# A change to a kernel

A Trainium2 kernel in Tile. Each change is traced through the code before it is run; then its result is given, and at the end why.

## The inputs

From the reference program:

~~~python
D_MODEL = 2048
BATCH = 1
SEQ = 256
DEPTH = 2
HEAD_DIM = 128
ROPE_THETA = 10000.0
EPS = 1e-6
NEG = -1e30
BLOCK = 128
CONV_CH = D_MODEL // 2
CONV_WIDTH = 31
NSA_Q_HEADS = (D_MODEL // 2) // HEAD_DIM
NSA_KV_GROUPS = 2
NSA_CMP_LEN = 32
NSA_CMP_STRIDE = 16
NSA_CMP_HIDDEN = 256
NSA_SEL_LEN = 64
NSA_TOPK = 8
NSA_WINDOW = 256
NSA_SEL_QBLOCK = 64
NSA_FORCE = 1e6
SWA_Q_HEADS = (D_MODEL // 2) // HEAD_DIM
SWA_KV_HEADS = 2
SWA_WINDOW = 128
GMLP_CH = D_MODEL // 2
GMLP_GROUPS = GMLP_CH // HEAD_DIM
GMLP_CHUNK = 128
D_FF = 11 * D_MODEL // 4
FFN_CONV_WIDTH = 3
N_EVEN = (DEPTH + 1) // 2
N_ODD = DEPTH // 2
NSA_KV_W = NSA_KV_GROUPS * HEAD_DIM
SWA_KV_W = SWA_KV_HEADS * HEAD_DIM
EVEN_SPLITS = (2 * CONV_CH, NSA_Q_HEADS * HEAD_DIM) + (NSA_KV_W,) * 6 + (3 * NSA_Q_HEADS,)
ODD_SPLITS = (SWA_Q_HEADS * HEAD_DIM, SWA_KV_W, SWA_KV_W, 2 * GMLP_CH)
EVEN_IN = sum(EVEN_SPLITS)
ODD_IN = sum(ODD_SPLITS)
EVEN_MIX = CONV_CH + NSA_Q_HEADS * HEAD_DIM
~~~

The reference program's inputs, by name, type and shape:

~~~text
x: float32 [1, 256, 2048]
c: float32 [1, 2048]
positions: int32 [1, 256]
ada_w: float32 [2, 2048, 12288]
ada_b: float32 [2, 12288]
norm_g: float32 [2, 2, 2048]
ffn_w_up: float32 [2, 2048, 11264]
ffn_conv_w: float32 [2, 3, 11264]
ffn_conv_b: float32 [2, 11264]
ffn_w_down: float32 [2, 5632, 2048]
ev_w_in: float32 [1, 2048, 4632]
ev_w_out: float32 [1, 2048, 2048]
ev_conv_w: float32 [1, 31, 1024]
ev_conv_b: float32 [1, 1024]
ev_conv_ln_g: float32 [1, 1024]
ev_conv_ln_b: float32 [1, 1024]
ev_q_norm: float32 [1, 128]
ev_k_norm: float32 [1, 3, 128]
ev_cmp_k_pos: float32 [1, 32, 128]
ev_cmp_k_w1: float32 [1, 4096, 256]
ev_cmp_k_w2: float32 [1, 256, 128]
ev_cmp_v_pos: float32 [1, 32, 128]
ev_cmp_v_w1: float32 [1, 4096, 256]
ev_cmp_v_w2: float32 [1, 256, 128]
od_w_in: float32 [1, 2048, 3584]
od_w_out: float32 [1, 2048, 2048]
od_q_norm: float32 [1, 128]
od_k_norm: float32 [1, 128]
od_sinks: float32 [1, 8]
od_gmlp_ln_g: float32 [1, 1024]
od_gmlp_ln_b: float32 [1, 1024]
od_gmlp_w_s: float32 [1, 8, 128, 128]
od_gmlp_b_s: float32 [1, 8, 128]
~~~

## The kernel

This version passes the check below. Parts that the changes do not touch are left out, as marked.

~~~python
from contextlib import ExitStack
import concourse.bass as bass
import concourse.tile as tile
from concourse import mybir
from concourse.masks import make_identity
from concourse._compat import with_exitstack
F32 = mybir.dt.float32
F32R = mybir.dt.float32r
I32 = mybir.dt.int32
AF = mybir.ActivationFunctionType
ALU = mybir.AluOpType
AX = mybir.AxisListType
ENG = mybir.EngineType
P = 128
D = 2048
T = 256
NT = 2
KD = D // P
FF = 5632
KF = FF // P
NQ = 4
QK = KF // NQ
FIRST = 7
FIRST_U = 6
HEADS = 8
NC = 15
L = 32
EPS = 1e-6
NEG = -1e30
SCALE = 128.0 ** -0.5
RAW = 2048
PIECE = 1024
TWO_PI = 6.283185307179586
C1 = 6.28125
C2 = 0.0019350051879882812
C3 = 3.0199159819572e-07
MAGIC = 12582912.0
AHEAD = 2
ADA_BUFS = 6
LOADS = 2
NRAW = 3
NSPLIT = 3
TAPS_ACT = 10
TAPS_LAST = 9
PER = 4
CAP = 4.0
LEAD = 4
STATS = 3
SPREAD = 2
ADA_O = 0.0
LO_A = 0.25
ADA_A = 0.25
CONV_A = 0
CONV_1 = 0.7
CONV_2 = 2.0
CONV_3 = 1.2
CONV_OUT = 4
PRE = 5
SP = (7, 10)
LO_0 = 0.0
LO_1 = 0.25
LO_2 = 0.25
LO_3 = 0.25
LO_T = 0.25
ADA_T = 0.4
LO_F = 0.25
ADA_1 = 0.5
ADA_2 = 0.5
ADA_3 = 0.6
ADA_F0S = 0.45
ADA_F0U = 0.42
ADA_F0D = 0.22
ADA_L1 = 0.0
# ... lines 74 to 80 stand in the diff
        self.loads, self.pieces = [], []
        self.raw, self.parts = {}, {}
        self.nload = self.nsplit = self.taken = 0
        self.debt, self.share = 0.0, 0.0
    def want(self, src, nk, w, cuts=None, split=True):
        k0 = 0
        while k0 < nk:
            n = min(nk - k0, RAW // w)
            c = cuts
            if c is None:
                parts = -(-n // (PIECE // w))
                c = [(n * (u + 1) // parts - n * u // parts) * w for u in range(parts)]
            self.loads.append((src[:, k0 * w:(k0 + n) * w], n * w))
            o = 0
            for m in c:
                self.pieces.append((len(self.loads) - 1, o, m, split))
                o += m
            k0 += n
    def want_raw(self, src, n):
        self.loads.append((src, n))
        self.pieces.append((len(self.loads) - 1, 0, n, False))
    def load_to(self, i):
        while self.nload <= min(i, len(self.loads) - 1):
            src, n = self.loads[self.nload]
            raw = self.pool.tile([P, RAW], F32, tag="raw", name="raw", bufs=NRAW)
            self.nc.sync.dma_start(raw[:, :n], src)
            self.raw[self.nload] = raw
            self.nload += 1
    def split_to(self, i):
        nc = self.nc
        while self.nsplit <= min(i, len(self.pieces) - 1):
            load, o, n, split = self.pieces[self.nsplit]
            self.load_to(load + (LOADS if split else 1))
            raw = self.raw[load][:, o:o + n]
            if split:
                hi = self.pool.tile([P, PIECE], F32R, tag="whi", name="whi", bufs=NSPLIT)
                lo = self.pool.tile([P, PIECE], F32R, tag="wlo", name="wlo", bufs=NSPLIT)
                nc.scalar.activation(hi[:, :n], raw, AF.Copy)
                self.debt += self.share * n
                eng = nc.vector
                if self.debt > 0:
                    self.debt -= n
                    eng = nc.gpsimd
                eng.tensor_sub(lo[:, :n], raw, hi[:, :n].bitcast(F32))
                self.parts[self.nsplit] = (hi, lo)
            else:
                self.parts[self.nsplit] = raw
            self.nsplit += 1
    def take(self):
        i = self.taken
        self.split_to(i + AHEAD)
        self.taken += 1
        return self.parts.pop(i), self.pieces[i][2]
@with_exitstack
def trunk(ctx, tc, a, out):
    nc = tc.nc
    V, S, G, PE = nc.vector, nc.scalar, nc.gpsimd, nc.tensor
    ctx.enter_context(tc.manual_schedule(engines={ENG.PE, ENG.DVE, ENG.Activation, ENG.Pool}))
    const = ctx.enter_context(tc.tile_pool(name="const", bufs=1))
    wp = ctx.enter_context(tc.tile_pool(name="wp", bufs=3))
    hm = ctx.enter_context(tc.tile_pool(name="hm", bufs=12))
    sm = ctx.enter_context(tc.tile_pool(name="sm", bufs=2))
    psum = ctx.enter_context(tc.tile_pool(name="psum", bufs=8, space=bass.MemoryType.PSUM))
    def bank():
        return psum.tile([P, 512], F32, tag="bank", name="bank")
    cc = const.tile([P, 3, P], F32, name="cc")
    sn = const.tile([P, 3, P], F32, name="sn")
    cB = const.tile([P, D], F32, name="cB")
    xT = const.tile([P, KD, T], F32, name="xT")
    adab = const.tile([P, 192], F32, name="adab")
    normg = const.tile([P, 4, KD], F32, name="normg")
    posi = const.tile([P, 3], I32, name="posi")
    inv = const.tile([P, 64], F32, name="inv")
    mod = const.tile([P, 2, 96], F32, name="mod")
    ident = const.tile([P, P], F32, name="ident")
    onesm = const.tile([P, P], F32, name="onesm")
    W = Weights(nc, wp)
    def want_out(i):
        for b in range(SP[i] + PRE):
            W.want(a[f"out1_{i}"][b], 8, P, split=i > 0)
# ... lines 161 to 180 left out
    def want_pairs(c0, c1):
        for c in range(c0, c1):
# ... lines 183 to 198 left out
    for k in range(KD // 2):
        W.want(a["od_u1"][k], 2, FIRST_U * P, split=False)
# ... lines 201 to 205 left out
    for c in range(8 - FIRST_U):
# ... lines 207 to 216 left out
    def ada_load(n):
        while len(loaded) < n and queue:
# ... lines 219 to 227 left out
    def ada():
# ... lines 229 to 233 left out
        V.tensor_tensor_reduce(w, w, cB, 1.0, adab[:, i * 96 + j:i * 96 + j + 1], ALU.mult, ALU.add, m)
        done.add((i, j))
        ada_load(source[1])
    def modulation(i, j):
        while (i, j) not in done:
# ... lines 239 to 257 left out
    def tick():
        credit["jobs"] = min(credit["jobs"] + rate["jobs"], CAP)
        while jobs and credit["jobs"] >= 1:
# ... lines 261 to 266 left out
    hooks, beside = [], []
    def hook():
        for q in (hooks, beside):
            f = q.pop(0) if q else None
            if f:
                f()
    def take():
        w = W.take()
        advance()
        hook()
        tick()
        return w
    def drain():
        while steps or waiting:
            advance()
    def flush():
        drain()
        while jobs:
# ... lines 285 to 288 left out
    def mm_t(o, w, s_, x, start, stop):
        if isinstance(w, tuple):
            hi, lo = w
            PE.matmul(o, hi[:, s_], x[:, 0], start=start, stop=False)
            PE.matmul(o, hi[:, s_], x[:, 1], start=False, stop=False)
            PE.matmul(o, lo[:, s_], x[:, 0], start=False, stop=stop)
        else:
            PE.matmul(o, w[:, s_], x, start=start, stop=stop)
    def mm_n(o, w, s_, x, start, stop):
        for t in range(NT):
            ts_ = slice(t * P, (t + 1) * P)
            if isinstance(w, tuple):
                hi, lo = w
                PE.matmul(o[t], x[:, 0, ts_], hi[:, s_], start=start, stop=False)
                PE.matmul(o[t], x[:, 0, ts_], lo[:, s_], start=False, stop=False)
                PE.matmul(o[t], x[:, 1, ts_], hi[:, s_], start=False, stop=stop)
            else:
                PE.matmul(o[t], x[:, ts_], w[:, s_], start=start, stop=stop)
    def run_t(o, act, kts, start=True, stop=True):
        n = 0
        while n < len(kts):
# ... lines 310 to 314 left out
    def proj_t(act, nk=KD):
        o = bank()[:, :T]
        run_t(o, act, range(nk))
        return o
    def proj_n(width, act, at=None):
        o = [bank()[:, :width] for _ in range(NT)]
        kt = 0
        while kt < KD:
# ... lines 323 to 330 left out
    def rsqrt(v, n, pr=P):
# ... lines 332 to 334 left out
        V.tensor_scalar(ti, v.bitcast(I32), 1, None, op0=ALU.logical_shift_right)
        V.tensor_scalar(y.bitcast(I32), ti, -1.0, float(0x5F3759DF), op0=ALU.mult, op1=ALU.add)
        for _ in range(3):
            V.tensor_tensor(t, y, y, op=ALU.mult)
            V.scalar_tensor_tensor(t, v, -0.5, t, op0=ALU.mult, op1=ALU.mult)
            V.scalar_tensor_tensor(y, t, 1.5, y, op0=ALU.add, op1=ALU.mult)
        return y
    def broadcast(dst, col):
        dg = sm.tile([P, P], F32, tag="diag", name="diag")
        V.tensor_scalar(dg, ident, col, None, op0=ALU.mult)
        PE.matmul(dst, onesm, dg, start=True, stop=True)
    ssq = {}
    def square_in(kt):
# ... lines 348 to 351 left out
        def add():
# ... lines 353 to 356 left out
        return [square, add]
    def token_rstd():
        pt = bank()
        for t in range(NT):
            PE.matmul(pt[:, t:t + 1], ssq[0][:, t * P:(t + 1) * P], onesm[:, 0:1], start=True, stop=True)
        v = sm.tile([P, NT], F32, tag="rv", name="rv")
        V.tensor_scalar(v, pt[:, :NT], 1.0 / D, EPS, op0=ALU.mult, op1=ALU.add)
        return rsqrt(v, NT)
    def on_all(r):
        p = bank()
# ... lines 367 to 371 left out
    class Modulated:
# ... lines 373 to 378 left out
        def gain(self, kt):
# ... lines 380 to 382 left out
            if kt not in self.known:
                self.known.add(kt)
                V.scalar_tensor_tensor(gs, sc, 1.0, normg[:, 2 * self.i + self.which, kt:kt + 1], op0=ALU.add,
                                       op1=ALU.mult)
            return gs, sh
        def raw(self, kt):
            while self.nraw <= min(kt + 1, KD - 1):
# ... lines 390 to 398 left out
        def outer(self, n):
            first = [bank()[:, :T + 1] for _ in range(n)]
            r = None
            ada_rate, rate["ada"] = rate["ada"], ADA_O
            for kt in range(KD):
                x = self.raw(kt)
                w, _ = take()
                if kt == STATS:
                    drain()
# ... lines 408 to 441 left out
        def __call__(self, kt):
            while self.n <= min(kt + 1, KD - 1) and self.n < KD:
# ... lines 444 to 446 left out
            while len(self.open) > self.n - 1 - kt:
                self.end()
            return self.tiles[kt // 2][:, kt % 2]
    def add_into_x(o, kt, i, gate, then, *before):
        g = modulation(i, gate * 16 + kt)
        fs = [lambda: V.scalar_tensor_tensor(xT[:, kt], o, g, xT[:, kt], op0=ALU.mult, op1=ALU.add)]
        waiting.append([*before, *fs, *then])
    def out_first(i, mix, first, finish, ready, ada_rate):
# ... lines 455 to 458 left out
        for b in range(SP[i]):
            o = bank()[:, :T]
# ... lines 461 to 463 left out
        pre = [bank()[:, :T] for _ in range(PRE)]
        for b in range(PRE):
            run_t(pre[b], mix, half1, True, False)
            if b == PRE - 1 - LEAD:
                hooks.extend(finish)
        while hooks:
            hook()
# ... lines 471 to 481 left out
    def out_rest(i, then, mix, half2, parts):
        for b in range(PRE, KD):
# ... lines 484 to 486 left out
            if u < SP[i]:
                o = bank()[:, :T]
# ... lines 489 to 501 left out
    def rope(w, n, nh, tab):
        pr = n.shape[0]
        w = w[:pr, :nh]
        G.tensor_tensor(w[:, :, :64], n[:, :, 64:], sn[:pr, tab:tab + 1, :64].to_broadcast([pr, nh, 64]), op=ALU.mult)
        G.tensor_tensor(w[:, :, 64:], n[:, :, :64], sn[:pr, tab:tab + 1, 64:].to_broadcast([pr, nh, 64]), op=ALU.mult)
        def rest():
            V.tensor_tensor(n, n, cc[:pr, tab:tab + 1].to_broadcast([pr, nh, P]), op=ALU.mult)
            V.tensor_tensor(n, n, w, op=ALU.add)
        return rest
    def transposed(n, nh):
        p = bank()
        for j in range(nh):
            PE.transpose(p[:, j * P:(j + 1) * P], n[:, j], ident)
# ... lines 515 to 529 left out
    def ffn(i, rest, last, split, up, down):
        with tc.tile_pool(name=f"ffn{i}", bufs=2) as fp:
# ... lines 532 to 537 left out
            def conv(o, jj, ab):
# ... lines 539 to 541 left out
                V.scalar_tensor_tensor(y[:, 1:], o[:, :T - 1], w[:, 1:2], y[:, 1:], op0=ALU.mult, op1=ALU.add)
                V.scalar_tensor_tensor(y[:, 2:], o[:, :T - 2], w[:, 0:1], y[:, 2:], op0=ALU.mult, op1=ALU.add)
# ... lines 544 to 553 left out
            def gated(k, q):
                if k == QK - 1:
                    drain()
# ... lines 557 to 564 left out
            cols = fp.tile([P, FIRST], F32, name="cols", bufs=1)
            for b in range(FIRST):
                u = fp.tile([P, T], F32, tag="u", name="u", bufs=FIRST)
                def norm(b=b, u=u):
                    V.tensor_copy(cols[:, b:b + 1], first[b][:, T:T + 1])
                    V.tensor_tensor(u, first[b][:, :T], h.bc, op=ALU.mult)
                def shift(b=b, u=u):
                    S.activation(u, u, AF.Identity, bias=cols[:, b:b + 1])
# ... lines 573 to 595 left out
            if last:
                drain()
# ... lines 598 to 613 left out
    nc.sync.dma_start(inv, a["inv"].partition_broadcast(P))
    V.memset(onesm, 1.0)
    make_identity(nc, ident)
    for u in range(4):
        p = bank()
        PE.matmul(p, onesm[0:1, :], crow[0:1, u * 512:(u + 1) * 512], start=True, stop=True)
# ... lines 620 to 625 left out
    def tables():
# ... lines 627 to 634 left out
        for shift, dst, bias in ((0.25, cc, TWO_PI / 4), (0.0, sn, 0.0)):
            r = dst[:, :, 64:]
            G.tensor_scalar(k, ang, 1.0 / TWO_PI, shift, op0=ALU.mult, op1=ALU.add)
            G.tensor_scalar(k, k, MAGIC, MAGIC, op0=ALU.add, op1=ALU.subtract)
            for n, c in enumerate((C1, C2, C3)):
                G.tensor_scalar(m, k, -c, None, op0=ALU.mult)
                G.tensor_tensor(r, m, r if n else ang, op=ALU.add)
                yield
            G.tensor_scalar(r, r, bias, 3.1415925, op0=ALU.add, op1=ALU.min)
# ... lines 644 to 648 left out
    oc = [bank()[:, :T] for _ in range(2)]
    ok = [bank() for _ in range(NT)]
    oq = [[bank() for _ in range(NT)] for _ in range(2)]
# ... lines 652 to 671 left out
    with tc.tile_pool(name="l0", bufs=2) as lp:
        gains = lp.tile([P, 2, 271], F32, tag="sc1", name="gains", bufs=3).rearrange("p a b -> p (a b)")
        gains = gains[:, :512].rearrange("p (a b) -> p a b", b=P)
        nc.sync.dma_start(gains.rearrange("p a b -> p (a b)"), a["gains"][:, :512].partition_broadcast(P))
# ... lines 676 to 699 left out
        def windows(kv, g, o):
# ... lines 701 to 704 left out
            def add(half):
                V.tensor_tensor(
                    ab[kv][:, 16 * half:16 * half + 16, g],
                    z[:, 16 * half:16 * half + 16 * NC].rearrange("p (n l) -> p l n", l=16),
                    pe[:, kv, 16 * half:16 * half + 16].unsqueeze(2).to_broadcast([P, 16, NC]), op=ALU.add)
            return lambda: (add(0), add(1))
        def hidden(kv):
            hid = bank()[:2 * NC, :256]
            for u4 in range(4):
                raw, _ = take()
                for u in range(8):
                    l = u4 * 8 + u
                    PE.matmul(hid, ab[kv][:, l].rearrange("p a b -> p (a b)"), raw[:, u * 256:(u + 1) * 256],
                              start=l == 0, stop=l == L - 1)
            return hid
        def compressed(kv, hid, then):
            hs = lp.tile([2 * NC, 256], F32, tag="k1", name="hs", bufs=4)
            hT = lp.tile([P, 2, 2 * NC], F32, tag="hT", name="hT", bufs=1)
            def silu():
                S.activation(hs, hid, AF.Tanh, scale=0.5)
                V.tensor_scalar(hs, hs, 1.0, None, op0=ALU.add)
                V.scalar_tensor_tensor(hs, hs, 0.5, hid, op0=ALU.mult, op1=ALU.mult)
            def turn():
                p = bank()
                for u in range(2):
                    PE.transpose(p[:, u * 2 * NC:(u + 1) * 2 * NC], hs[:, u * P:(u + 1) * P], ident[:2 * NC, :2 * NC])
                S.activation(hT, p[:, :4 * NC].rearrange("p (a b) -> p a b", a=2), AF.Copy)
            def second():
                kc = bank()
                for g in range(2):
                    for u in range(2):
                        PE.matmul(kc[:NC, g * P:(g + 1) * P], hT[:, u, g * NC:(g + 1) * NC],
# ... lines 737 to 755 left out
        def taps(o):
            c = len(ys)
            while c > 1 and c - 2 not in tapped:
                jobs.pop(0)()
            xp = xps[c % 2]
            V.scalar_tensor_tensor(xp[:, 30:], glu.pop(0), 1.0, o, op0=ALU.add, op1=ALU.mult)
# ... lines 762 to 769 left out
            def job(n):
# ... lines 771 to 776 left out
                for j in vecs[n * PER:(n + 1) * PER]:
                    w = cvw[:, c, j:j + 1]
                    d = (y, ye)[(j - n_act) % 2]
                    if j == n_act:
                        V.tensor_scalar(d, xp[:, j:j + T], w, cvw[:, c, 31:32], op0=ALU.mult, op1=ALU.add)
                    elif j == n_act + 1:
                        V.tensor_scalar(d, xp[:, j:j + T], w, None, op0=ALU.mult)
                    else:
                        V.scalar_tensor_tensor(d, xp[:, j:j + T], w, d, op0=ALU.mult, op1=ALU.add)
                if n == njobs - 1:
                    tapped.add(c)
# ... lines 788 to 808 left out
        def mean():
            mu = bank()
            PE.matmul(mu[:, :T], onesm, norm["s"], start=True, stop=True)
# ... lines 812 to 828 left out
        def layer_stats():
            s, s2 = norm["s"], norm["s2"]
            pt = bank()
            for t in range(NT):
                ts_ = slice(t * P, (t + 1) * P)
                PE.matmul(pt[:, t:t + 1], s[:, ts_], onesm[:, 0:1], start=True, stop=True)
                PE.matmul(pt[:, 2 + t:3 + t], s2[:, ts_], onesm[:, 0:1], start=True, stop=True)
# ... lines 836 to 839 left out
            V.scalar_tensor_tensor(v_, mz[:, 1], EPS, v_, op0=ALU.add, op1=ALU.subtract)
# ... lines 841 to 843 left out
        def layer_scale():
            norm["bc"] = bank()
# ... lines 846 to 858 left out
        def squares(i):
            for u in (2 * i, 2 * i + 1):
                head_squares(zs[u], 4, s24[:, u])
        def roots():
            flat = s24.rearrange("p a b -> p (a b)")
            V.tensor_scalar(flat, flat, 1.0 / P, EPS, op0=ALU.mult, op1=ALU.add)
# ... lines 865 to 867 left out
        def scaled(i):
# ... lines 869 to 875 left out
        def roped_rest():
            while later:
                later.pop(0)()
        def roped(i):
# ... lines 880 to 890 left out
        hooks.append(lambda: (squares(0), adds[0]()))
        hooks.append(lambda: (squares(1), adds[1]()))
        hooks.append(lambda: (squares(2), masks()))
        hooks.append(roots)
        hooks.append(lambda: scaled(0))
        hooks.append(lambda: (scaled(1), roped(0)))
        hooks.append(lambda: (scaled(2), roped_rest()))
        hooks.append(lambda: roped(1))
        hooks.append(lambda: (turned_in(0), roped_rest()))
        hooks.append(lambda: roped(2))
        hooks.append(lambda: (turned_in(1), roped_rest()))
        hooks.append(None)
        hooks.append(lambda: turned_in(2))
# ... lines 904 to 914 left out
        def gates():
            g_ = gate.rearrange("p t h b -> p t (h b)")
            S.activation(g_, vn[:, :, 256:280], AF.Tanh, scale=0.5)
            V.tensor_scalar(g_, g_, 1.0, None, op0=ALU.add)
# ... lines 919 to 921 left out
        hooks.append(None)
        hooks.append(gates)
        for g in range(2):
            o = proj_t(h)
            defer(lambda g=g, o=o: hooks.append(windows(1, g, o)))
        key = {}
        def key_norm(kc):
            s2 = sm.tile([P, 4], F32, tag="nrs", name="nrs")[:NC, :2]
            head_squares(kc, 2, s2)
            V.tensor_scalar(s2, s2, 1.0 / P, EPS, op0=ALU.mult, op1=ALU.add)
# ... lines 932 to 934 left out
        def key_turn():
            p = bank()
            for g in range(2):
                PE.transpose(p[:, g * NC:(g + 1) * NC], key["n"][:, g], ident[:NC, :NC])
# ... lines 939 to 942 left out
        hooks += compressed(0, hidden(0), key_norm)
# ... lines 944 to 946 left out
        hooks.append(key_rope)
        hooks.append(roped_rest)
        hooks.append(key_turn)
# ... lines 950 to 952 left out
        hooks += rest
# ... lines 954 to 956 left out
        def scores(hd):
# ... lines 958 to 960 left out
            for t in range(NT):
                lhs = q[:, hd % 4, t * P:(t + 1) * P]
                s1 = bank()
                PE.matmul(s1[:, :271], lhs, KT[:, g, :271], start=True, stop=True)
                out_.append(s1)
            s2 = bank()
            PE.matmul(s2[:, :256], lhs, KT[:, g, 271:], start=True, stop=True)
            return (*out_, s2)
        def weights(banks):
            parts = []
            for t in range(NT):
# ... lines 972 to 975 left out
                if t == 0:
                    V.tensor_tensor(sc, s1[:, :271], cm, op=ALU.add)
                else:
                    S.activation(sc[:, :256], s1[:, :256], AF.Copy)
                    V.tensor_tensor(sc[:, 256:271], s1[:, 256:271], va, op=ALU.add)
                    V.tensor_tensor(sc2[:, 1, :256], banks[2][:, :256], cm[:, :256], op=ALU.add)
                both = sc2[:, :, :256].rearrange("p t (b k) -> p b t k", b=2)
                cmp_ = sc[:, 256:271]
                V.tensor_reduce(nm[:, 0:1], cmp_, axis=AX.X, op=ALU.max, negate=True)
                V.tensor_reduce(nm[:, 1:3], both, axis=AX.XY, op=ALU.max, negate=True)
# ... lines 986 to 996 left out
                V.reciprocal(su, su)
                V.tensor_tensor(su, su, gate[:, t, hd], op=ALU.mult)
                V.scalar_tensor_tensor(cmp_, cmp_, su[:, 0:1], vm[:, t], op0=ALU.mult, op1=ALU.mult)
        def weighted(parts):
            for both, cmp_, su, _ in parts:
                for b in range(2):
                    S.activation(both[:, b], both[:, b], AF.Copy, scale=su[:, 1 + b:2 + b])
        def turn(parts):
            o, ps = bank(), [bank(), bank()]
            for t, (both, cmp_, _, _) in enumerate(parts):
                for kt in range(t + 1):
                    for b in range(2):
                        PE.transpose(ps[t][:, (2 * kt + b) * P:(2 * kt + b + 1) * P], both[:, b, kt], ident)
                PE.transpose(o[:NC, (2 + t) * P:(3 + t) * P], cmp_, ident)
            pT = lp.tile([P, 6, P], F32, tag="pT", name="pT", bufs=1)
            pC = lp.tile([NC, T], F32, tag="pC", name="pC", bufs=1)
            V.tensor_copy(pT[:, 2:].rearrange("p a b -> p (a b)"), ps[1])
            S.activation(pT[:, :2].rearrange("p a b -> p (a b)"), ps[0][:, :256], AF.Copy)
            S.activation(pC, o[:NC, 2 * P:], AF.Copy)
            return o, pT, pC
        def outputs(hd, o, pT, pC):
            g = hd // 4
            PE.matmul(o[:, :T], vcn[:, g], pC, start=True, stop=False)
            for t in range(NT):
                for kt in range(t + 1):
                    for b in range(2):
                        PE.matmul(o[:, t * P:(t + 1) * P], vblk(kt, b, g), pT[:, 2 * t + 2 * kt + b],
                                  start=False, stop=t == 1 and kt == 1 and b == 1)
            defer(lambda: S.activation(mix(8 + hd), o[:, :T], AF.Copy))
        prob = {}
        def stage_a(hd):
            if hd < HEADS:
                banks = scores(hd)
            if 0 <= hd - 2 < HEADS:
                prob[hd - 2] = turn(prob[hd - 2])
            if hd < HEADS:
                prob[hd] = weights(banks)
            if 0 <= hd - 1 < HEADS:
                weigh(hd - 1, prob[hd - 1])
        def stage_b(hd):
            if 0 <= hd - 2 < HEADS:
                outputs(hd - 2, *prob.pop(hd - 2))
            if hd < HEADS:
                exps(prob[hd])
            if 0 <= hd - 1 < HEADS:
                weighted(prob[hd - 1])
        rate.update(ada=ADA_3, jobs=CONV_3)
        W.share = LO_3
        fill()
        for hd in range(HEADS + 2):
            hooks.append(lambda hd=hd: stage_a(hd))
            hooks.append(lambda hd=hd: stage_b(hd))
        for _ in range(9):
            fill()
        while hooks:
            hook()
        rate.update(ada=ADA_T, jobs=CONV_OUT)
        W.share = LO_T
        def finish():
            flush()
            centre(7)
        def ready(c):
            drain()
            if c < 6:
                normed(c + 2)
            if c < 7:
                activated(c + 1)
        drain()
        rest = out_first(0, mix, 1, [finish, None, layer_stats, layer_scale, lambda: normed(0),
                                      lambda: (normed(1), activated(0))], ready, ADA_OUT)
    h = ffn(0, rest, None, ADA_F0S, ADA_F0U, ADA_F0D)
    rate["ada"] = 0.0
    W.share = LO_L1
    put, mix = mix_store()
    with tc.tile_pool(name="l1", bufs=2) as lp:
        gains = lp.tile([P, 2, P], F32, name="gains1", bufs=1)
        nc.sync.dma_start(gains.rearrange("p a b -> p (a b)"), a["gains"][:, 512:].partition_broadcast(P))
        sk = lp.tile([P, HEADS], F32, name="sk", bufs=1)
        nc.sync.dma_start(sk, a["sinks"].partition_broadcast(P))
        ws = lp.tile([P, 8, P], F32, name="ws", bufs=1)
# ... lines 1077 to 1082 stand in the diff
        KT = lp.tile([P, 2, T], F32, name="KT1", bufs=1)
        vn = lp.tile([P, NT, 256], F32, name="vn1", bufs=1)
        qT = [lp.tile([P, 4, T], F32, tag="qT", name="qT1") for _ in range(2)]
        v = lp.tile([P, NT, 1024], F32, name="gv", bufs=1)
        def heads(o, nh, scale, gain, dst):
            zs = [o[t][:, :nh * P].rearrange("p (a b) -> p a b", b=P) for t in range(NT)]
            s = sm.tile([P, 6, 4], F32, tag="s24", name="s24")[:, :NT, :nh]
            s8 = sm.tile([P, 8], F32, tag="s8", name="s8")[:, :NT * nh]
            n = hm.tile([P, NT, 4, P], F32, tag="hm", name="n1")
            def squares():
                for t in range(NT):
                    head_squares(zs[t], nh, s[:, t])
            def scaled():
                V.tensor_scalar(s, s, 1.0 / P, EPS, op0=ALU.mult, op1=ALU.add)
                V.tensor_copy(s8.rearrange("p (a b) -> p a b", b=nh), s)
                r = rsqrt(s8, NT * nh)
                if scale != 1.0:
                    V.tensor_scalar(r, r, scale, None, op0=ALU.mult)
                for t in range(NT):
                    head_scale(zs[t], nh, r[:, nh * t:nh * t + nh], lambda j: gain, n[:, t, :nh])
            def roped():
                for t in range(NT):
                    rests.append(rope(lp.tile([P, 4, P], F32, tag="nr1", name="nrw"), n[:, t, :nh], nh, t))
            def roped_rest():
                for f in rests:
                    f()
            def turned():
# ... lines 1110 to 1116 stand in the diff
        for c in range(FIRST_U):
            def norm_u(c=c):
                V.tensor_copy(colu[:, c:c + 1], first[c][:, T:T + 1])
                V.tensor_tensor(us[c], first[c][:, :T], h.bc, op=ALU.mult)
            waiting.append([norm_u])
        advance()
        o = proj_n(512, h)
        G.memset(cm, 0.0)
        G.affine_select(cm, cm, pattern=[[-1, P]], compare_op=ALU.is_ge, fill=NEG, base=0, channel_multiplier=1)
        G.memset(wm, 0.0)
        G.affine_select(wm, wm, pattern=[[1, P]], compare_op=ALU.is_gt, fill=NEG, base=0, channel_multiplier=-1)
        G.tensor_scalar(nsk, sk, -1.0, None, op0=ALU.mult)
        G.affine_select(ws, ws, pattern=[[0, 8], [1, P]], compare_op=ALU.is_ge, fill=0.0, base=0, channel_multiplier=-1)
        rate["ada"] = ADA_L1
        steps.append([lambda t=t, o=o: S.activation(vn[:, t], o[t][:, 256:], AF.Copy) for t in range(NT)])
        hooks.extend(heads(o, 2, 1.0, gains[:, 1], KT))
        o = proj_n(512, h)
# ... lines 1134 to 1139 stand in the diff
            for t in range(NT):
                w = P * (t + 1)
                PE.matmul(s1[t][:, :w], qT[g][:, hd % 4, t * P:(t + 1) * P], KT[:, g, :w], start=True, stop=True)
            return s1
        def weights1(hd, banks):
            parts = []
            for t in range(NT):
                s1, w = banks[t], P * (t + 1)
                sc = lp.tile([P, w], F32, tag=f"sc{t}", name="sc1", bufs=3)
                V.tensor_tensor(sc[:, w - P:w], s1[:, w - P:w], cm, op=ALU.add)
                if t == 1:
                    V.tensor_tensor(sc[:, :P], s1[:, :P], wm, op=ALU.add)
                nm = sm.tile([P, 3], F32, tag="nm", name="nm1", bufs=6)[:, 0:1]
                V.tensor_reduce(nm, sc, axis=AX.X, op=ALU.max, negate=True)
                V.tensor_tensor(nm, nm, nsk[:, hd:hd + 1], op=ALU.min)
                su = sm.tile([P, 3], F32, tag="su", name="su1", bufs=6)
                parts.append((sc, su, nm))
            return parts
        def exps1(hd, parts):
            for sc, su, nm in parts:
                S.activation(sc, sc, AF.Exp, bias=nm, accum_out=su[:, 0:1])
                S.activation(su[:, 1:2], sk[:, hd:hd + 1], AF.Exp, bias=nm)
        def weigh1(parts):
            for _, su, _ in parts:
                V.tensor_add(su[:, 0:1], su[:, 0:1], su[:, 1:2])
                V.reciprocal(su[:, 0:1], su[:, 0:1])
        def weighted1(parts):
            for sc, su, _ in parts:
                S.activation(sc, sc, AF.Copy, scale=su[:, 0:1])
        def turned1(parts):
            pp = bank()
            for t, (sc, _, _) in enumerate(parts):
                for kt in range(t + 1):
                    c0 = t * P if kt == 0 else 2 * P
                    PE.transpose(pp[:, c0:c0 + P], sc[:, kt * P:(kt + 1) * P], ident)
            pT = lp.tile([P, 384], F32, tag="pT", name="pT1", bufs=1)
            V.tensor_copy(pT, pp[:, :384])
            return pT
        def outputs1(hd, pT):
            g = hd // 4
            o = bank()
            PE.matmul(o[:, :T], vn[:, 0, g * P:(g + 1) * P], pT[:, :T], start=True, stop=False)
            PE.matmul(o[:, P:T], vn[:, 1, g * P:(g + 1) * P], pT[:, T:], start=False, stop=True)
            defer(lambda: put(hd, o[:, :T]))
        prob = {}
        def stage1_a(hd):
            if hd < HEADS:
                banks = scores1(hd)
            if 0 <= hd - 2 < HEADS:
                prob[hd - 2] = turned1(prob[hd - 2])
            if hd < HEADS:
                prob[hd] = weights1(hd, banks)
            if 0 <= hd - 1 < HEADS:
                weigh1(prob[hd - 1])
        def stage1_b(hd):
            if 0 <= hd - 2 < HEADS:
                outputs1(hd - 2, prob.pop(hd - 2))
            if hd < HEADS:
                exps1(hd, prob[hd])
            if 0 <= hd - 1 < HEADS:
                weighted1(prob[hd - 1])
        for hd in range(HEADS + 2):
            hooks.append(lambda hd=hd: stage1_a(hd))
            hooks.append(lambda hd=hd: stage1_b(hd))
        def gates_in(o, c):
            for t in range(NT):
                V.tensor_copy(v[:, t, c * 512:(c + 1) * 512], o[t])
# ... lines 1207 to 1217 stand in the diff
            for c in range(2):
                V.bn_stats(st[:, t, c], v[:, t, c * 512:(c + 1) * 512])
            V.bn_aggr(mv[:, t], st[:, t])
        def centred():
            e = sm.tile([P, NT], F32, tag="bve", name="bve")
            V.tensor_scalar(e, mv[:, :, 1], EPS, None, op0=ALU.add)
# ... lines 1224 to 1253 stand in the diff
            put(8 + c, us[c])
            drain()
        rate["ada"] = 0.0
        rest = out_first(1, mix, 0, [], ready1, ADA_L1)
    ffn(1, rest, out, ADA_F1, ADA_F1, ADA_F1)
def layout(inputs):
    import numpy as np
    x = {k: np.asarray(v) for k, v in inputs.items()}
    c = np.ascontiguousarray
    def cols(v):
        v = v.reshape(v.shape[:-1] + (-1, P))
        return c(np.moveaxis(v, -1, 0))
    def blocks(w):
        k, n = w.shape
        return c(w.reshape(k // P, P, n // P, P).transpose(2, 1, 0, 3)).reshape(n // P, P, k)
    def outer(w):
        n, k = w.shape[-4], w.shape[-2]
        w = np.moveaxis(w, (-2, -3, -4), (-4, -3, -2))
        w = w.reshape(w.shape[:-4] + (k // 2, 2, P, n * P))
        return c(np.moveaxis(w, -3, -2)).reshape(w.shape[:-4] + (k // 2, P, 2 * n * P))
    def rows(w):
        k, n = w.shape
        return c(w.reshape(k // P, P, n).transpose(1, 0, 2)).reshape(P, -1)
    a = {}
    a["c"] = x["c"]
    a["xT"] = c(x["x"][0].T.reshape(KD, P, T).transpose(1, 0, 2))
    ends = np.arange(NC) * 16 + 31
    pos = x["positions"][0]
    p3 = np.zeros((P, 3), pos.dtype)
    p3[:, 0], p3[:, 1], p3[:NC, 2] = pos[:P], pos[P:], pos[ends]
    a["pos"] = p3
    a["inv"] = (10000.0 ** (-np.arange(0, P, 2).astype(np.float64) / P)).astype(np.float32)[None]
    a["adaw"] = c(x["ada_w"].transpose(0, 2, 1)).reshape(2, 96, P, D)
    a["adab"] = cols(x["ada_b"].reshape(1, -1)).reshape(P, 192)
    a["normg"] = cols(x["norm_g"].reshape(4, D))
    a["gains"] = np.concatenate([x["ev_q_norm"][0], x["ev_k_norm"][0].reshape(-1), x["od_q_norm"][0], x["od_k_norm"][0]])[None]
    a["fcw"] = c(np.concatenate([cols(x["ffn_conv_w"]), cols(x["ffn_conv_b"])[:, :, None]], axis=2).transpose(0, 1, 3, 2))
    wup = np.stack([blocks(w) for w in x["ffn_w_up"]]).reshape(2, 2, KF, P, KD, P).transpose(0, 2, 1, 3, 4, 5)
    w = wup[:, :QK].reshape(2, 2 * QK, P, KD, P)
    a["wup1"] = outer(w[:, :FIRST])
    a["wup2"] = c(w[:, FIRST:]).reshape(2, 2 * QK - FIRST, P, D)
    a["wup"] = c(wup[:, QK:]).reshape(2, KF - QK, 2, P, D)
    wdn = np.stack([blocks(w) for w in x["ffn_w_down"]]).reshape(2, KD, P, NQ, QK * P)
    a["wdn"] = c(wdn.transpose(0, 3, 1, 2, 4))
    w = x["ev_w_in"][0]
    s = dict(zip("a q kc vc ks vs kw vw gl".split(), np.split(w, np.cumsum([2048, 1024] + [256] * 6), axis=1)))
    a["ev_a"] = blocks(s["a"]).reshape(2, 8, P, D).transpose(1, 0, 2, 3).reshape(16, P, D)
    a["ev_1"] = np.concatenate([s["kc"], s["ks"], s["kw"], s["q"]], axis=1).reshape(KD, P, 1792)
    v = np.concatenate([s["vs"], s["gl"], s["vw"]], axis=1)
    a["ev_v"] = np.stack([rows(v[:, :268]), rows(v[:, 268:])])
    a["ev_c"] = blocks(s["vc"])
    a["cmp_w1"] = np.stack([rows(x["ev_cmp_k_w1"][0]), rows(x["ev_cmp_v_w1"][0])])
    a["cmp_w2"] = np.stack([rows(x["ev_cmp_k_w2"][0]), rows(x["ev_cmp_v_w2"][0])], axis=1)
    a["cmp_pos"] = c(np.stack([x["ev_cmp_k_pos"][0].T, x["ev_cmp_v_pos"][0].T], axis=1))
    a["cvw"] = c(np.concatenate([cols(x["ev_conv_w"][0]), cols(x["ev_conv_b"]), cols(x["ev_conv_ln_g"]),
                                 cols(x["ev_conv_ln_b"])], axis=1).transpose(0, 2, 1))
    w = x["od_w_in"][0]
    a["od_q"] = np.stack([rows(w[:, :512]), rows(w[:, 512:1024])])
    a["od_kv"] = rows(w[:, 1024:1536])
    u = blocks(w[:, 1536:2560])
    a["od_u1"] = outer(u.reshape(8, P, KD, P)[:FIRST_U])
# ... lines 1315 to 1321 stand in the diff
        w = blocks(x[("ev_w_out", "od_w_out")[i]][0])
        v = w.reshape(KD, P, 2, 8, P)
        a[f"out1_{i}"] = np.concatenate([v[PRE:PRE + SP[i], :, first], v[:PRE, :, first]]).reshape(SP[i] + PRE, P, 1024)
        a[f"out3_{i}"] = v[PRE:PRE + SP[i], :, 1 - first].reshape(SP[i], P, 1024)
        v = v[:PRE, :, 1 - first].transpose(2, 1, 0, 3).reshape(4, 2, P, PRE * P)
        a[f"out2_{i}"] = v.transpose(0, 2, 1, 3).reshape(4, P, 2 * PRE * P)
        a[f"out4_{i}"] = w[PRE + SP[i]:]
    return {k: np.ascontiguousarray(v) for k, v in a.items()}
def kernel(**inputs):
    import numpy as np
    import concourse.bacc as bacc
    from concourse.bass_utils import run_bass_kernel_spmd
    arrays = layout(inputs)
    nc = bacc.Bacc("TRN2", target_bir_lowering=False, num_devices=1)
    aps = {k: nc.dram_tensor(k, v.shape, mybir.dt.from_np(v.dtype), kind="ExternalInput").ap()
           for k, v in arrays.items()}
    out = nc.dram_tensor("out", (P, KD, T), F32, kind="ExternalOutput").ap()
    with tile.TileContext(nc) as tc:
        trunk(tc, aps, out)
    r = run_bass_kernel_spmd(nc, [arrays], core_ids=[0])
    y = r.results[0]["out"]
    return np.ascontiguousarray(y.transpose(2, 1, 0)).reshape(1, T, D)
~~~

## The check

Each version is built for the chip and then run in the instruction-level simulator with its race detector on. The run must end, and the outputs must be finite and agree with the reference within bounds. A version can fail by a data race, a semaphore race, a deadlock, NaN or inf, wrong values, a read of memory that it has not written, or a refusal by the build. The simulator fills memory that was never written with NaN and refuses most reads of bytes that still belong to an earlier tile. Tile gives a tile its slot at its first write; tiles of one tag take their slots in the order in which the code first writes them, while other ready work may be reordered; a deadlock over slots is found when the kernel is built.

## Change 1, to the kernel above

~~~diff
--- before.py
+++ after.py
@@ -74,7 +74,7 @@
 ADA_F1 = 0.1
 CONV = 1.6
 ADA_OUT = 0.45
-LO_L1 = 0.25
+LO_L1 = 0.0
 class Weights:
     def __init__(self, nc, pool):
         self.nc, self.pool = nc, pool
@@ -1077,6 +1077,8 @@
         nc.sync.dma_start(ws, a["od_ws"])
         bs = lp.tile([P, 8, P], F32, name="bs", bufs=1)
         nc.sync.dma_start(bs.rearrange("p a b -> p (a b)"), a["od_bs"].partition_broadcast(P))
+        ln = lp.tile([P, 2, 8], F32, name="ln", bufs=1)
+        nc.sync.dma_start(ln, a["od_ln"])
         cm = lp.tile([P, P], F32, name="cm1", bufs=1)
         wm = lp.tile([P, P], F32, name="wm", bufs=1)
         nsk = lp.tile([P, HEADS], F32, name="nsk", bufs=1)
@@ -1110,7 +1112,13 @@
                 for t in range(NT):
                     S.activation(dst[:, :, t * P:(t + 1) * P], transposed(n[:, t], nh), AF.Copy)
             rests = []
-            return [squares, scaled, roped, roped_rest, None, turned]
+            return [squares, scaled, roped, roped_rest, None, None, turned]
+        def offsets(c0):
+            p = bank()
+            PE.matmul(p, onesm, ws[:, c0:c0 + 4].rearrange("p a b -> p (a b)"), start=True, stop=True)
+            for c in range(c0, c0 + 4):
+                V.scalar_tensor_tensor(bs[:, c], p[:, (c - c0) * P:(c - c0 + 1) * P], ln[:, 1, c:c + 1], bs[:, c],
+                                       op0=ALU.mult, op1=ALU.add)
         first = h.outer(FIRST_U)
         us = [lp.tile([P, T], F32, tag="gu", name="gu", bufs=8) for _ in range(8)]
         colu = lp.tile([P, FIRST_U], F32, name="colu", bufs=1)
@@ -1134,6 +1142,7 @@
         hooks.extend(heads(o, 4, SCALE, gains[:, 0], qT[0]))
         o = proj_n(512, h)
         beside.extend(heads(o, 4, SCALE, gains[:, 0], qT[1]))
+        beside.extend([lambda: offsets(0), lambda: offsets(4)])
         def scores1(hd):
             g = hd // 4
             s1 = [bank() for _ in range(NT)]
@@ -1207,11 +1216,8 @@
         for c in range(2):
             o = proj_n(512, h)
             defer(lambda o=o, c=c: gates_in(o, c))
-        while hooks:
-            hook()
         st = sm.tile([P, NT, 2, 6], F32, tag="bst", name="bst")
         mv = sm.tile([P, NT, 2], F32, tag="bmv", name="bmv")
-        lns = []
         def gelu(t):
             S.activation(v[:, t], v[:, t], AF.Gelu_apprx_tanh)
         def stats(t):
@@ -1224,30 +1230,25 @@
             r = rsqrt(e, NT)
             for t in range(NT):
                 V.tensor_scalar(v[:, t], v[:, t], mv[:, t, 0:1], r[:, t:t + 1], op0=ALU.subtract, op1=ALU.mult)
-        def affine(j, t):
-            if t == 0:
-                lns.append(lp.tile([P, 1024], F32, tag="ln", name="ln", bufs=1))
-                nc.sync.dma_start(lns[j], a["od_ln"][:, j * 1024:(j + 1) * 1024].partition_broadcast(P))
-            V.tensor_tensor(v[:, t], v[:, t], lns[j], op=(ALU.mult, ALU.add)[j])
         def gelu_u(c0, c1):
             for c in range(c0, c1):
                 S.activation(us[c], us[c], AF.Gelu_apprx_tanh, bias=colu[:, c:c + 1])
-        hooks.extend([lambda: (drain(), gelu(0)), lambda: (gelu(1), stats(0)), lambda: (stats(1), gelu_u(0, 3)),
-                      lambda: (centred(), gelu_u(3, FIRST_U))])
-        for j in range(2):
-            for t in range(NT):
-                hooks.append(lambda j=j, t=t: affine(j, t))
+        beside.extend([lambda: (drain(), gelu(0)), lambda: (gelu(1), stats(0)), lambda: (stats(1), gelu_u(0, 3)),
+                       lambda: (centred(), gelu_u(3, FIRST_U))])
         def gated(c):
             p = bank()
             for t in range(NT):
                 PE.matmul(p[:, t * P:(t + 1) * P], v[:, t, c * P:(c + 1) * P], ws[:, c], start=True, stop=True)
             y = lp.tile([P, NT, P], F32, tag="gy", name="gy", bufs=1)
-            V.tensor_tensor(y, p[:, :T].rearrange("p (t k) -> p t k", k=P), bs[:, c:c + 1].to_broadcast([P, NT, P]),
-                            op=ALU.add)
+            V.scalar_tensor_tensor(y, p[:, :T].rearrange("p (t k) -> p t k", k=P), ln[:, 0, c:c + 1],
+                                   bs[:, c:c + 1].to_broadcast([P, NT, P]), op0=ALU.mult, op1=ALU.add)
             V.tensor_tensor(us[c], y.rearrange("p t k -> p (t k)"), us[c], op=ALU.mult)
         for c in range(FIRST_U, 8):
             o = proj_t(h)
             defer(lambda o=o, c=c: S.activation(us[c], o, AF.Gelu_apprx_tanh))
+        while hooks:
+            hook()
+        hooks.extend([None, None])
         for c in range(8):
             hooks.append(lambda c=c: gated(c))
         def ready1(c):
@@ -1315,7 +1316,7 @@
     a["od_u2"] = u[FIRST_U:]
     a["od_v"] = np.stack([rows(w[:, 2560:3072]), rows(w[:, 3072:])])
     a["sinks"] = x["od_sinks"]
-    a["od_ln"] = np.concatenate([x["od_gmlp_ln_g"], x["od_gmlp_ln_b"]], axis=1)
+    a["od_ln"] = cols(np.concatenate([x["od_gmlp_ln_g"], x["od_gmlp_ln_b"]], axis=0))
     a["od_ws"] = c(x["od_gmlp_w_s"][0].transpose(2, 0, 1))
     a["od_bs"] = x["od_gmlp_b_s"].reshape(1, -1)
     for i, first in ((0, 1), (1, 0)):
~~~

### Trace

1. The diff, hunk by hunk.
 - `LO_L1` goes from 0.25 to 0.0. It sets `W.share`, so it chooses VectorE or GpSimd for `tensor_sub` into `wlo`.
 - New `ln` tile [P, 2, 8] in pool `l1`, with one DMA from `od_ln`.
 - `heads` returns seven entries instead of six. New `offsets(c0)` takes one bank, reads `onesm`, `ws` and `ln[:, 1]`, and rewrites `bs`.
 - `beside` gains two `offsets` calls after the second q head group.
 - The `while hooks` loop moves from after the v projections to after the two `proj_t` calls. `lns` goes.
 - `affine` goes. The gelu/stats/centred steps move to `beside`, `gated` uses `ln[:, 0]`, and two `None` hooks are added.
 - `od_ln` in `layout` becomes `cols(...)` of a stack on axis 0.

2. Share. With `W.share = 0.0`, `self.debt += self.share * n` adds nothing. No positive debt is left over, since each piece sent to GpSimd lowers debt by n; the engine is VectorE. Both forms read SBUF `raw` and `hi` and write SBUF `lo`. Only the engine changes.

3. Is the layout of `ln` what the readers expect? The old slicing `[:, j * 1024:(j + 1) * 1024]` on an axis-1 stack shows each input is (1, 1024). Axis 0 gives (2, 1024); `cols` reshapes to (2, 8, 128) and moves the last axis first, giving (128, 2, 8). So `ln[p, 0, c]` is the gain and `ln[p, 1, c]` the bias of channel 128c + p. In `gated`, `v[:, t, c * P:(c + 1) * P]` is the stationary operand, so output partition p is that same channel.

4. Is the algebra equal? Before: sum over s of (v·g + b)·ws[s, q], plus bs[q]. After: g·sum(v·ws) + (b·sum(ws) + bs). In `offsets`, `onesm` [128, 128] as lhsT gives sum over s of `ws` in every output partition. Columns (c − c0)·128 onward belong to group c, matching `p[:, (c - c0) * P:(c - c0 + 1) * P]`. Calls 0 and 4 cover groups 0–3 and 4–7, each once, so the in-place `bs` update is not doubled. Equal up to fp32 rounding.

5. Does `offsets` see the masked `ws`? `G.affine_select(ws, ws, ...)` is written right after the first `proj_n`; `offsets` is queued two projections later. Tile tracks the write on Pool against the later PE read. `ln` and `bs` are filled by DMAs written before any reader. All bytes have a named writer.

6. Operand legality. The `offsets` matmul output is 512 fp32, exactly one 2 KiB bank, as the Trainium skill's PSUM page permits, with start and stop both set. Its `scalar_tensor_tensor` has one PSUM tensor (`p`), a [P, 1] pointer in SBUF and one SBUF tensor. In `gated`, `p` is the only PSUM tensor and `bs[:, c:c + 1].to_broadcast([P, NT, P])` is SBUF. That page allows at most one PSUM tensor input on VectorE, not counting pointer scalars. SBUF operands all start at partition 0.

7. Space. `ln` shrinks from 4096 bytes per partition to 64 and no other `l1` tile printed carries that tag. Net shrink.

8. Hook counts. With w = 512, `want` makes loads of four k-tiles and pieces of two, so a `proj_n` is 8 takes if its hidden `want` call uses default cuts (those lines are left out). The kv heads' 7 entries fit the q0 projection's 8 takes; the q0 heads' 7 fit q1's. Then `hooks` holds 20 stage entries and `beside` 9. The v projections give calls 0–15. The `turned` of q1 is `beside` entry 6; its first reader, `stage1_a(4)`, is entry 8 of `hooks`. `qT[1]` is written in time. `offsets` run at calls 7 and 8.

9. The moved gelu chain. It joins `beside` after the v projections. Each `proj_t` is 2 takes (one load of 2048, two pieces), so calls 16–19 run the four entries beside stages 8 and 9. Call 16 runs `drain()` before `gelu(0)`, so the deferred `gates_in` is issued before `gelu(0)`. Then come stats(0), stats(1) and `centred`. `st` and `mv` are created before those calls. `gated(0)` enters `hooks` only after those calls, so `centred` precedes it. If projections had fewer takes, `while hooks` would still call `hook()`, which also pops `beside`; at least 20 calls cover its 13 entries.

10. PSUM slots. Could more than 8 banks be open with their release later in program order? At call 0: two for v, two for q1 (until `scaled`), two for `scores1`: six. At call 6: two v, `s1` twice (released by `weights1`), one `pp` released in `turned1`, perhaps one deferred output, then `transposed` banks evacuated at once by ScalarE. `offsets` takes one and its four VectorE reads follow directly. In the u2 phase: one or two projection banks, one deferred output, one `pp`. The peak stays under eight.

11. Slots of `hm` (12). Each n is now held one hook longer. Whether `h` and the mix store also sit in `hm` is left out; a 4 KiB tile size would suggest 8 for `h`. Then at call 6, n of q1 plus the first mix tile make 10, and four mix tiles with no n left make 12. The longer hold alone does not exceed that.

12. The riskiest move: attention outputs now finish at call 19, where `outputs1(7)` defers `put(7, ...)`. No `drain()` is printed before layer 1's `out_first`, whose first matmuls read mix entries 0–7. Is `put(7)` written first? `drain()` at call 16 empties the queue; put(6) is deferred at call 17, us[6] after the first `proj_t`, put(7) at call 19, us[7] afterwards. Even at one step per `advance()`, calls 18 and 19 issue put(6) and us[6], and the first take in `out_first` issues put(7). `take` runs `advance()` before it returns the weights, hence before a matmul that uses them. The bodies of `advance` and lines 455–458 are left out, so the margin is thin but the printed order holds.

13. Remaining order: us[6] and us[7] are issued a take or two into `out_first`, while `gated(6)` comes eight hook entries later. `while hooks` inside `out_first` finishes all `gated` before `ready1` calls `put(8 + c, us[c])`. `gy` with one buffer is consumed by the next VectorE line.

14. Weighing. No certain fault was met. The riskiest new access is the read of mix entry 7 in `out_first`, closed by `advance()` inside `take`; next is the folded `bs`, closed by the `offsets` entries standing ahead of the gelu chain in `beside`. The forecast is a pass, with residual doubt from the omitted step-queue lines and slot counts.

Verdict before the run: it passes the check (chance of passing: 83 in 100).

### Result

The version read memory that it had not written, or went out of bounds.

~~~text
RuntimeError: Attempt to read data for sbuf tensor mix_13479 (id: 1811) accessed memory that's potentially conflicting with
  - n1_12762 (line 1093, id: 1695)
~~~

## Trying a fix

The simulator refused a read of a `mix` tile because some of its bytes still belonged to an `n1` tile, line 1093, the q/k head buffer with tag `hm`. So a reader came before its writer. The change moved `while hooks` and let attention stages run through the u2 projections. By the trace's count, `stage1_b(9)` runs at the last of those takes, so `outputs1(7)` defers `put(7, ...)` there; the moved loop calls `hook()`, never `advance()`. The first takes in `out_first` then read mix entries 0 to 7. Step 12 trusted one `advance()`; likely the left-out queue needs more. The version before had four takes in between. A repair must empty the queue before `out_first`, as layer 0's `drain()` does; after the loop, every `put` is queued.

~~~diff
--- before.py
+++ after.py
@@ -1249,4 +1249,5 @@
         while hooks:
             hook()
+        drain()
         hooks.extend([None, None])
         for c in range(8):
~~~

After the hook loop all eight `outputs1` calls have queued their puts, so `drain()` writes whatever of mix entries 0 to 7 is still queued, and also any `us` tile still queued, before `out_first` traces a matmul. It allocates no tile of its own and evacuates banks earlier, so PSUM pressure should not rise. The two `None` entries and the `gated` order stay. The doubt left is the hidden queue code and a later fault that this stop concealed, such as one in `gated`. Chance of passing: 88 in 100.

The patched version passed the check.

The run confirms that emptying the queue after the hook loop is enough; the patched version was not run on a chip. How many `advance()` calls a `put` takes stays a guess at left-out lines. The patch cures the fault and keeps the change. Two sentences of the try were too wide. "Every `put` is queued" holds for entries 0 to 7 alone, because `ready1` calls `put(8 + c, us[c])` later. A repair need only issue the puts of entries 0 to 7 before their first read, and emptying the queue is one way to do so. The printed code shows no other place to mend.

## Why change 1 failed

Most reads of bytes that still belong to an earlier tile are refused; the message and the stated check give that rule. Before the change, `lambda: (drain(), gelu(0))` entered `hooks` after the loop, so the first `proj_t` take emptied the queue behind the last deferred `put`. A chip would be harmed: Tile orders by the written program, so the matmul would take the old values and nothing would make it wait.

The trace in hindsight. Step 12 visited the right place and closed it wrongly: "the first take in `out_first` issues put(7)" and "Even at one step per `advance()`". It assumed, without checking, that one `advance()` issues a whole deferred entry, and it relied on a margin of one take.

The printed code showed the danger. `defer` is handed a lambda to run later, and the boundary before `out_first(0, mix, ...)` prints an explicit `drain()`; this one had none. Step 12 noted that absence and still passed it. Its "the printed order holds" is therefore false, and so is step 14's "closed by `advance()` inside `take`".

Step 9's and step 12's call numbers rest on unprinted `want` calls, so "call 19" was not established. Step 13's "a take or two" has the same weakness, and for us[6] it contradicts step 12, which lets call 19 issue us[6] even at the slowest rate it considered. The `offsets` algebra, the layout and the operand steps are not contradicted by the result.

To carry over. When a loop that defers writes is moved next to the code that reads them, show that each deferred write is issued before its first read. A `drain()` between the last deferral and the first read does that; later takes do it only where the code of the queue shows that there are enough of them.
